# A change to a kernel

A Trainium2 kernel in raw Bass. Each change is traced through the code before it is run; then its result is given, and at the end why.

## The inputs

From the reference program:

~~~python
D_MODEL = 1024
BATCH = 1
SEQ = 512
DEPTH = 1
DEC_BATCH = 8
DEC_SEQ = 1
PAST_LEN = 256
PAGE_SIZE = 128
D_HEAD = 64
A_GROUPS = 3
A_HEADS = 4
A_WINDOWS = (128, 512, 2048)
A_DILATIONS = (1, 4, 16)
B_HEADS = 8
B_LOGIT_OFFSET = -6.0
D_FF = 2816
Q_BLOCK = 128
ALIBI_MAX_EXP = 8.0
RMS_EPS = 1e-6
kernel_name = 'hybrid_dilated_stickbreak_macaron_step'
_drawn_inputs = setup_inputs
def setup_inputs(seed: int = 0) -> dict:
    key = jax.random.key(seed)
    ks = iter(jax.random.split(key, 32))
    f32 = jnp.float32
    def normal(shape, scale):
        return scale * jax.random.normal(next(ks), shape, f32)
    def gain():
        return 1.0 + normal((DEPTH, D_MODEL), 0.05)
    n_pages = PAST_LEN // PAGE_SIZE
    n_used = DEC_BATCH * n_pages
    n_phys = (5 * n_used + 3) // 4
    wa = A_GROUPS * A_HEADS * D_HEAD
    wb = B_HEADS * D_HEAD
    w_in_cols = 3 * wa + 3 * wb + 2 * D_MODEL
    inputs = {}
    inputs['x_prompt'] = normal((BATCH, SEQ, D_MODEL), 1.0)
    inputs['x_sample'] = normal((DEC_BATCH, DEC_SEQ, D_MODEL), 1.0)
    inputs['cache_a1_kv'] = normal((DEPTH, DEC_BATCH, min(A_WINDOWS[0], PAST_LEN), 2, A_HEADS, D_HEAD), 1.0)
    inputs['cache_a2_kv'] = normal((DEPTH, DEC_BATCH, min(A_WINDOWS[1], PAST_LEN), 2, A_HEADS, D_HEAD), 1.0)
    inputs['cache_a3_kv'] = normal((DEPTH, DEC_BATCH, min(A_WINDOWS[2], PAST_LEN), 2, A_HEADS, D_HEAD), 1.0)
    inputs['cache_b_kv'] = normal((DEPTH, n_phys, PAGE_SIZE, 2, B_HEADS, D_HEAD), 1.0)
    perm = jax.random.permutation(next(ks), n_phys)
    inputs['page_table'] = perm[:n_used].reshape(DEC_BATCH, n_pages).astype(jnp.int32)
    inputs['g_ffn1_pre'] = gain()
    inputs['g_ffn1_post'] = gain()
    inputs['w1_gate'] = normal((DEPTH, D_MODEL, D_FF), D_MODEL ** -0.5)
    inputs['w1_up'] = normal((DEPTH, D_MODEL, D_FF), D_MODEL ** -0.5)
    inputs['w1_down'] = normal((DEPTH, D_FF, D_MODEL), D_FF ** -0.5)
    inputs['g_mix_pre'] = gain()
    inputs['g_mix_post'] = gain()
    inputs['w_in'] = normal((DEPTH, D_MODEL, w_in_cols), D_MODEL ** -0.5)
    inputs['b_sb'] = B_LOGIT_OFFSET + normal((DEPTH, B_HEADS), 0.5)
    inputs['p_a'] = normal((DEPTH, A_HEADS * D_HEAD, D_MODEL), (A_HEADS * D_HEAD) ** -0.5)
    inputs['p_b'] = normal((DEPTH, wb, D_MODEL), wb ** -0.5)
    inputs['w_o'] = normal((DEPTH, D_MODEL, D_MODEL), D_MODEL ** -0.5)
    inputs['g_ffn2_pre'] = gain()
    inputs['g_ffn2_post'] = gain()
    inputs['w2_gate'] = normal((DEPTH, D_MODEL, D_FF), D_MODEL ** -0.5)
    inputs['w2_up'] = normal((DEPTH, D_MODEL, D_FF), D_MODEL ** -0.5)
    inputs['w2_down'] = normal((DEPTH, D_FF, D_MODEL), D_FF ** -0.5)
    return inputs
def setup_inputs(seed=0):
    import zlib
    import numpy as np
    out = dict(_drawn_inputs(seed))
    spreads = {}
    factors = {'g_ffn2_post': 3.739}
    for name, (base, spread) in spreads.items():
        noise = np.random.default_rng([zlib.crc32(name.encode()), seed]).standard_normal(out[name].shape)
        drawn = base * np.exp(spread * noise) if base else spread * noise
        out[name] = __import__('jax').numpy.asarray(drawn.astype(out[name].dtype))
    for name, factor in factors.items():
        out[name] = (out[name] * factor).astype(out[name].dtype)
    return out
~~~

## The kernel

This version passes the check below. Parts that the changes do not touch are left out, as marked.

~~~python
from contextlib import ExitStack
import concourse.bass as bass
from concourse import mybir
F32 = mybir.dt.float32
F32R = mybir.dt.float32r
I32 = mybir.dt.int32
ALU = mybir.AluOpType
ACT = mybir.ActivationFunctionType
AX = mybir.AxisListType
P = 128
D = 1024
KD = D // P
SEQ = 512
NB = SEQ // P
DEC = 8
T = SEQ + DEC
G = 2
TG = T // G
FF = 2816
CW = 256
CH = KD * CW
# ... lines 22 to 24 left out
KC = -(-KF // KD)
DH = 64
AG, AH, BH = 3, 4, 8
# ... lines 28 to 32 left out
FAR = 1e30
FFN1, QKV, GA, GB, PA, PB, WO, FFN2 = 0, 34, 49, 53, 57, 58, 60, 64
CHUNKS = 98
R_FFN1, R_QKV, R_GA, R_GB, R_PA, R_PB, R_WO, R_FFN2 = 0, 26, 41, 45, 49, 53, 57, 61
def slope(g, h):
    return 2.0 ** (-8.0 * (g * AH + h + 1) / (AG * AH))
class Placed:
    def __init__(self, nc, at):
        self.nc, self.at = nc, at
    def __call__(self, name, shape, dt=F32):
# ... lines 43 to 45 left out
        t = self.nc.alloc_sbuf_tensor_at(name, shape, dt, offset=self.at)
        self.at += -(-n // 32) * 32
        return t
def step_program(nc, w_stream, x_t, gains_in, b_rows, consts, sample_bias, ka_cache, va_cache1,
# ... lines 50 to 52 left out
    perm = Placed(nc, base)
    h = perm("h", [P, KD, T])
    w_hi = perm("w_hi", [P, 2, CH], F32R)
    w_lo = perm("w_lo", [P, 2, CH], F32R)
    raw = perm("raw", [P, 2, CH])
# ... lines 58 to 64 stand in the diff
    stat = perm("stat", [P, 16])
    warm = perm("warm", [P, 1])
    tmp = perm("tmp", [P, 2, TG])
    sqa = perm("sqa", [P, 4, TG])
    sqb = perm("sqb", [P, 2, TG])
    acc = perm("acc", [P, G, TG])
# ... lines 71 to 77 stand in the diff
    hid_lo = ffn("hid_lo", [P, KF, T], F32R)
    sg = ffn("sg", [P, 4, TG])
    mix = Placed(nc, R)
    oa_hi = mix("oa_hi", [P, 2, T], F32R)
    oa_lo = mix("oa_lo", [P, 2, T], F32R)
    q_a = mix("q_a", [P, 6, T])
    k_a = mix("k_a", [P, 6, T])
    v_a = mix("v_a", [P, NB, WA])
    vt = mix("vt", [P, 2, T])
    v_self = mix("v_self", [DEC, WA])
    k_self = mix("k_self", [P, 6, DEC])
    qz_a = mix("qz_a", [P, 6, DEC, AH])
    qz_b = mix("qz_b", [P, 4, DEC, BH])
# ... lines 91 to 93 left out
    tri = mix("tri", [P, P])
    work = mix.at
    sc = mix("sc", [P, 2, 768])
    p_t = mix("p_t", [P, 2, 768])
    q_b = mix("q_b", [P, 4, T])
    k_b = mix("k_b", [P, 4, T])
    v_b = mix("v_b", [P, NB, WB])
    spare = mix.at
    late = Placed(nc, R + 8320)
    ob_hi = late("ob_hi", [P, 4, T], F32R)
    ob_lo = late("ob_lo", [P, 4, T], F32R)
    gate_a = late("gate_a", [P, KD, T])
    m_at = late.at
    ring = [late(f"ring{i}", [P, 512]) for i in range(3)] + [Placed(nc, spare)("ring3", [P, 512])]
    late = Placed(nc, work)
    beta = late("beta", [P, 2, 512])
# ... lines 110 to 113 left out
    va_1 = values("va_1", [P, DEC, 256])
    va_23 = values("va_23", [83, DEC, 256])
    blocks = ring + [Placed(nc, work + 2048 * i)(f"block{i}", [P, 512]) for i in range(8)]
    s_a = Placed(nc, R + 54784)("s_a", [P, 2, 211])
    flat = lambda t: t[:, :, :].rearrange("p a b -> p (a b)")
    s_beta = flat(sqa)[:, 0:512].rearrange("p (r k) -> p r k", r=2)
    s_keep = flat(sqa)[:, 512:1024].rearrange("p (r k) -> p r k", r=2)
    s_suffix = flat(tmp)[:, 0:514].rearrange("p (r k) -> p r k", r=2)
    pt_a = flat(acc)[:, 0:512].rearrange("p (n c) -> p n c", c=P)
    pt_b = flat(root)[:, 0:512].rearrange("p (n c) -> p n c", c=P)
    folded = [flat(tmp)[:, 0:512], flat(sqa)[:, 0:512], flat(sqa)[:, 512:1024]]
    end = Placed(nc, m_at)
    m_hi = end("m_hi", [P, KD, T], F32R)
    m_lo = end("m_lo", [P, KD, T], F32R)
    gate_b = end("gate_b", [P, KD, T])
    assert dist1 is not None and max(ffn.at, spare + 2048, end.at) <= nc.sbuf_usable_end
    sqh = [sqb[:, 0, :], sqb[:, 1, :], sqa[:, 0, :], sqa[:, 1, :]]
    m_tmp = [tmp[:, 0, :], tmp[:, 1, :], sqb[:, 0, :], sqb[:, 1, :]]
    psum = [nc.alloc_psum_tensor(f"bank{i}", [P, 512], F32) for i in range(8)]
    bank = psum[0:4]
    sum_post, sum_pre = psum[4:6], psum[6:8]
    s1, s2, tb, ob = psum[4:8]
    ctx = ExitStack()
# ... lines 137 to 143 stand in the diff
        hi_made = sem("hi_made")
        lo_made = sem("lo_made")
        part_used = sem("part_used")
# ... lines 147 to 152 left out
        post_summed = sem("post_summed")
# ... lines 154 to 209 left out
        pool_own = sem("pool_own")
# ... lines 211 to 221 left out
        def tg(g):
            return slice(g * TG, (g + 1) * TG)
# ... lines 224 to 227 left out
        def sample_columns(dst, r=None):
# ... lines 229 to 231 left out
        def wait_chunk_used(eng, n):
            if n < FFN1 + 2 * UPS:
                eng.wait_ge(full[3], R_FFN1 + n - FFN1 + 1)
            elif n < QKV:
# ... lines 236 to 240 left out
            elif n < PA:
                eng.wait_ge(full[3], R_QKV + n - QKV + 1)
# ... lines 243 to 269 left out
        def _(sp):
            def load(n, slot, size=CH):
                src = w_stream[n] if isinstance(n, int) else w_stream[bass.ds(n, 1)].rearrange("a p c -> (a p) c")
                sp.dma_start(raw[:, slot, 0:size], src[:, 0:size]).then_inc(raw_in[slot], 16)
            def load_next(n):
# ... lines 275 to 277 left out
                start = FFN1 if n < QKV else FFN2
                down = n - start - 2 * UPS
                short = down >= 0 and (n < QKV or n >= FFN2) and down % KC == KC - 1
                load(n, n % 2, (KF - KD * (KC - 1)) * CW if short else CH)
            def ffn_loads(n0):
                with sp.Fori(0, UPS - 1) as i:
                    for s in range(2):
                        sp.wait_ge(lo_made, n0 + 2 * i + 1 + s)
# ... lines 286 to 308 stand in the diff
            def store_k(c):
                sp.wait_ge(read[3], R_QKV + c + 1)
                if c == 3:
                    sp.dma_start(ka1_t, k_a[:, 0:2, SEQ - P:T]).then_inc(ka_out, 16)
# ... lines 313 to 318 left out
            def store_v_sample(n, c):
                sp.wait_ge(read[3], R_QKV + c + 1)
                sp.dma_start(vs_t[:, 2 * n:2 * n + 2, :], vt[:, :, SEQ:T]).then_inc(vs_out, 16)
# ... lines 322 to 331 left out
            for n in range(QKV + 2, GB):
                load_next(n)
                c = n - QKV - 3
# ... lines 335 to 369 left out
            sp.dma_start(s_a[:, :, :].rearrange("p r k -> p (r k)"), sample_bias).then_inc(s_bias, 16)
# ... lines 371 to 406 left out
        def _(pool):
# ... lines 408 to 455 left out
            pool.wait_ge(full[3], R_QKV)
            pool.memset(qz_a[:], 0.0).then_inc(pool_own, 1)
            pool.memset(qz_b[:], 0.0).then_inc(pool_own, 1)
            los(QKV + 4, QKV + 5)
            los(QKV + 5, QKV + 8)
            pool.wait_ge(read[3], R_QKV + 6)
            pool.tensor_copy(k_self[:], k_a[:, :, SEQ:T]).then_inc(pool_own, 1)
            los(QKV + 8, QKV + 13)
            los(QKV + 13, GB + 1)
            pool.wait_ge(pool_own, 3)
            for b in range(DEC):
# ... lines 467 to 469 left out
                for g, col in enumerate((128, 193, 210)):
                    dst = ring[b % 4][:, 0:422].rearrange("p (t k) -> p t k", t=2)
                    pool.tensor_copy(dst[:, :, col], k_self[:, 2 * g:2 * g + 2, b]).then_inc(self_in, 1)
# ... lines 473 to 482 left out
        def _(act):
            def hi_copy(slot):
                act.activation(w_hi[:, slot, :], raw[:, slot, :], ACT.Copy).then_inc(hi_made, 1)
            def hi(n):
# ... lines 487 to 492 left out
            def hi_by_halves(n):
                act.wait_ge(raw_in[n % 2], 16 * (n // 2 + 1))
                if n >= 2:
                    wait_chunk_used(act, n - 2)
                half = CH // 2
                act.activation(w_hi[:, n % 2, 0:half], raw[:, n % 2, 0:half], ACT.Copy).then_inc(hi_half, 1)
                act.activation(w_hi[:, n % 2, half:CH], raw[:, n % 2, half:CH], ACT.Copy).then_inc(hi_made, 1)
            def square_h(q, g):
                for t in range(KD):
# ... lines 502 to 508 left out
                    act.activation(sqh[t % 4], h[:, t, tg(g)], ACT.Square).then_inc(h_sq, 1)
# ... lines 510 to 540 left out
            def boundary(p, r0, n, read_out):
# ... lines 542 to 548 left out
                hi(n)
# ... lines 550 to 552 left out
                if p < 2:
                    take_root(sum_pre, h_summed, 16 * (p + 1) + 8, 0)
                square_out(p, r0, DNS - 1, 3)
                hi(n + 1)
                if p < 2:
                    u_top(p + 1, 0)
                take_root(sum_post, post_summed, 2 * p + 2, 1)
# ... lines 560 to 564 left out
            def ffn_up(n0, r0):
                hi_by_halves(n0 + 2)
                hi(n0 + 3)
# ... lines 568 to 574 left out
            def outputs(p, r0, n0, kc, read_out):
                for r in range(DNS - 2 if p == 1 else DNS - 1):
                    n = n0 + kc * r
                    for j in range(kc - 1):
                        hi(n + j + 2)
                    for b in range(4):
                        square_out(p, r0, r, b)
                    (hi_by_halves if p == 1 and r == 1 else hi)(n + kc + 1)
                    if r == 0:
                        warm_sqrt()
                if p != 1:
                    hi_by_halves(n0 + kc * DNS - 1)
                boundary(p, r0, n0 + kc * DNS, read_out)
            def project_out(c, b):
                g, t = divmod(b, 2)
                act.wait_ge(full[b], R_QKV + c + 1)
                kind, j = (c // 3, c % 3) if c < 9 else ((c - 9) // 2, (c - 9) % 2)
                if kind == 2:
                    v = c - 6 if c < 9 else c - 10
                    if b == 0 and v:
                        act.wait_ge(v_turned, 3 * v if v < 4 else 11)
                        act.wait_ge(vs_out, 16 * v)
                    dst, scale = vt[:, t, tg(g)], 1.0
                else:
                    dst = ((q_a, k_a) if c < 9 else (q_b, k_b))[kind][:, 2 * j + t, tg(g)]
                    scale = SCALE if kind == 0 else 1.0
# ... lines 601 to 608 stand in the diff
            u_top(0, 0)
            take_root(sum_pre, h_summed, 16, 1)
            hi(1)
# ... lines 612 to 615 left out
            outputs(0, R_FFN1 + 2 * UPS, FFN1 + 2 * UPS, KC, lambda b: project_out(0, b))
            def spread_q(dst, src, tiles, r):
                act.wait_ge(read[3], r)
                for half in range(2):
                    rows = slice(64 * half, 64 * half + 64)
# ... lines 621 to 633 stand in the diff
            def a_expo(u):
                act.wait_ge(a_max, u + 1)
                act.activation(sc[:, u % 2, :], sc[:, u % 2, :], ACT.Exp, bias=stat[:, 2 + u % 2:3 + u % 2],
                               accum_out=stat[:, 4 + u % 2:5 + u % 2]).then_inc(a_exp, 1)
            def a_top(u):
# ... lines 639 to 645 stand in the diff
                if u + 1 < 16:
                    a_expo(u + 1)
                for j in m2_pieces(u):
                    project_out(9 + j // 4, j % 4)
# ... lines 650 to 652 left out
                act.activation(p_t[:, u % 2, 0:512], tb[:], ACT.Copy).then_inc(a_pt_act, 1)
                for j in m2_pieces(u):
                    if j % 4 == 3:
                        hi(QKV + 9 + j // 4 + 2)
                if u == 8:
                    spread_q(qz_b, q_b, 4, R_QKV + 11)
            a_top(14)
            a_top(15)
            def b_sigmoid(w):
# ... lines 662 to 666 left out
                act.activation(beta[:, w % 2, 0:n], (s1, s2)[w % 2][:, 0:n], ACT.Sigmoid,
                               bias=bias_b[:, hd:hd + 1]).then_inc(b_beta, 1)
            def b_top(w):
# ... lines 670 to 672 left out
                act.activation(ob_hi[po:po + 64, hd // 2, i * P:(i + 1) * P], ob[po:po + 64, 0:P],
                               ACT.Copy).then_inc(b_hi, 1)
            def gate_out(dst, r0, j):
                c, b = divmod(j, 4)
                act.wait_ge(full[b], r0 + c + 1)
                act.activation(dst[:, 2 * c + b % 2, tg(b // 2)], out_of(b), ACT.Sigmoid).then_inc(read[b], 1)
# ... lines 679 to 689 left out
            for w in range(32):
# ... lines 691 to 700 left out
                act.activation(w_t[:, w % 2, 0:n], tb[:, 0:n], ACT.Copy).then_inc(b_wt, 1)
# ... lines 702 to 707 left out
            def fold_copy(x, src):
                act.activation(folded[x], src[:], ACT.Copy).then_inc(fold_copied, 1)
            def fold_top(x, src, dst, n):
                act.wait_ge(fold_turned, x + 1)
                for half in range(2):
                    rows = slice(64 * half, 64 * half + 64)
                    act.activation(dst[rows], fold_view(src, n)[rows, :, :, :, half], ACT.Copy).then_inc(s_hi, 1)
            for j in range(16):
# ... lines 716 to 721 left out
                if j == 7:
                    act.wait_ge(s_turned, 1)
                    turned = tb[:].rearrange("p (r n c) -> p r n c", r=2, n=2)
                    dst = pt_a.rearrange("p (r n) c -> p r n c", r=2)
                    act.activation(dst[:, :, 0, :], turned[:, :, 0, :], ACT.Copy).then_inc(s_pt, 1)
                    act.activation(dst[0:83, :, 1, :], turned[0:83, :, 1, :], ACT.Copy).then_inc(s_pt, 1)
# ... lines 728 to 731 left out
                if j == 11:
                    act.wait_ge(s_turned, 2)
                    act.activation(pt_b.rearrange("p n c -> p (n c)"), ob[:], ACT.Copy).then_inc(s_pt, 1)
# ... lines 735 to 748 left out
            def m_round(x):
                act.wait_ge(m_sum, x + 1)
                r, b = divmod(x, 4)
                act.activation(m_hi[:, 2 * r + b % 2, tg(b // 2)], m_tmp[x % 4], ACT.Copy).then_inc(m_top, 1)
# ... lines 753 to 760 left out
        def _(dve):
# ... lines 762 to 781 left out
            def h_of(p, g, between=None):
# ... lines 783 to 786 left out
                for s in range(2):
                    part = f[:, 2 * s:2 * s + 2, tg(g)]
                    dve.tensor_tensor(part, part, rinv[:, g:g + 1, :].to_broadcast([P, 2, TG]), ALU.mult)
# ... lines 790 to 792 left out
                for s in range(4):
                    if s >= 2:
                        dve.wait_ge(f_scaled, 2 * (2 * p + g) + s - 1)
                    part = h[:, 2 * s:2 * s + 2, tg(g)]
                    dve.tensor_tensor(part, part, f[:, 2 * s:2 * s + 2, tg(g)], ALU.add).then_inc(h_ready, 1)
            def take_out(p, r, b):
                g, t = divmod(b, 2)
                dve.wait_ge(post_sq, out_at(p, r, b) + 1)
                dve.tensor_scalar(f[:, 2 * r + t, tg(g)], out_of(b), gain[:, 2 * p + 1, 2 * r + t:2 * r + t + 1],
                                  None, ALU.mult).then_inc(read[b], 1)
                if r == 0 and t == 0:
                    dve.tensor_copy(acc[:, g, :], sqa[:, b, :]).then_inc(acc_added, 1)
                else:
                    dve.tensor_tensor(acc[:, g, :], acc[:, g, :], sqa[:, b, :], ALU.add).then_inc(acc_added, 1)
                drain()
            def outputs(p):
# ... lines 809 to 821 left out
                if p < 2:
                    u_low(p + 1, 0, range(KD // 2))
                take_out(p, DNS - 1, 3)
                if p < 2:
                    u_low(p + 1, 0, range(KD // 2, KD))
# ... lines 827 to 830 left out
            def ffn_up(r0):
                with dve.Fori(0, UPS) as i:
                    for b in range(4):
# ... lines 834 to 837 left out
                        drain()
                        top = hid_hi[:, bass.ds(2 * i + t, 1), tg(g)].rearrange("p a c -> p (a c)")
                        dve.tensor_copy(top, x)
# ... lines 841 to 846 stand in the diff
                dve.tensor_scalar(gain[:, site, :], gain[:, site, :], 0.5, None, ALU.mult).then_inc(consts_ready, 1)
            for g in range(G):
                u_scale(0, g)
# ... lines 850 to 852 left out
            def place_v(n):
                dst = v_a[:, :, n * 256:(n + 1) * 256] if n < 3 else v_b[:, :, (n - 3) * 256:(n - 2) * 256]
                c = 3 * n if n < 4 else 11
                for t in range(2):
                    dve.wait_ge(v_turned, c + t + 1)
                    dve.tensor_copy(dst[:, :, t * P:(t + 1) * P],
                                    (tb, ob)[t][:].rearrange("p (k c) -> p k c", k=NB)).then_inc(v_placed, 1)
            def place_v_samples(n):
                dve.wait_ge(v_turned, 3 * n + 3)
                dve.tensor_copy(v_self[:, n * 256:(n + 1) * 256], tb[0:DEC, 0:256]).then_inc(v_placed, 1)
            for n in range(2):
                place_v(n)
                place_v_samples(n)
            dve.wait_ge(mix_in, 64)
            def a_bias(u):
                r, hd = divmod(u, AH)
                x = sc[:, u % 2, :]
# ... lines 870 to 872 left out
                for g, (dst, src, dist) in enumerate(((x[:, 0:512], s1[:], dist1[:, 3 - r:515 - r]),
                                                      (x[:, 512:640], s2[:, 0:P], dist2[:]),
                                                      (x[:, 640:768], s2[:, P:2 * P], dist3[:]))):
                    dve.scalar_tensor_tensor(dst, dist, -slope(g, hd), src, ALU.mult, ALU.add).then_inc(a_biased, 1)
# ... lines 877 to 881 left out
            def a_norm(u):
# ... lines 883 to 885 left out
                dve.tensor_scalar(sc[:, u % 2, :], sc[:, u % 2, :], stat[:, 6 + u % 2:7 + u % 2], None,
                                  ALU.mult).then_inc(a_prob, 1)
            def a_low(u):
# ... lines 889 to 891 left out
                dve.tensor_tensor(oa_lo[po:po + 64, t, r:SEQ:4], ob[po:po + 64, 0:P],
                                  oa_hi[po:po + 64, t, r:SEQ:4].bitcast(F32), ALU.subtract).then_inc(a_lo, 1)
            a_bias(0)
            for u in range(16):
                if u == 0:
                    place_v(2)
                a_norm(u)
                if u == 0:
# ... lines 900 to 909 stand in the diff
                dve.tensor_copy(p_t[:, u % 2, 512:768], s2[:, 256:512]).then_inc(a_pt_dve, 1)
            a_low(14)
            a_low(15)
            def b_chain(w):
                i = w % NB
                n = (i + 1) * P
                x = beta[:, w % 2, 0:n]
                dve.wait_ge(b_beta, w + 1)
                dve.tensor_tensor(x[:, n - P:n], x[:, n - P:n], tri[:], ALU.mult)
# ... lines 919 to 925 left out
            def b_low(w):
# ... lines 927 to 929 left out
                dst = slice(i * P, (i + 1) * P)
                dve.tensor_tensor(ob_lo[po:po + 64, hd // 2, dst], ob[po:po + 64, 0:P],
                                  ob_hi[po:po + 64, hd // 2, dst].bitcast(F32), ALU.subtract).then_inc(b_lo, 1)
# ... lines 933 to 935 left out
            place_v(4)
# ... lines 937 to 949 left out
            dve.tensor_tensor(s_a[:], s_a[:], s1[:, 0:422].rearrange("p (r k) -> p r k", r=2), ALU.add)
            drain()
            dve.tensor_reduce(stat[:, 8:10], s_a[:], AX.X, ALU.max)
# ... lines 953 to 957 left out
            for r in range(2):
                dve.tensor_scalar(s_a[:, r, :], s_a[:, r, :], stat[:, 14 + r:15 + r], None,
# ... lines 960 to 967 left out
            dve.tensor_tensor(s_beta, s_beta, s_suffix[:, :, 1:257], ALU.mult).then_inc(s_prob, 1)
# ... lines 969 to 977 left out
            for x in range(16):
                r, b = divmod(x, 4)
                g, t = divmod(b, 2)
                part = gate_a[:, 2 * r + t, tg(g)]
# ... lines 982 to 984 left out
            def m_low(x):
                r, b = divmod(x, 4)
                where = (slice(None), 2 * r + b % 2, tg(b // 2))
# ... lines 988 to 990 left out
            for x in range(16):
                r, b = divmod(x, 4)
                where = (slice(None), 2 * r + b % 2, tg(b // 2))
# ... lines 994 to 1004 left out
        def _(pe):
            def product(b, slot, kw, k, cols, x_hi, x_lo, kx, first, last):
# ... lines 1007 to 1009 left out
                hi_x, lo_x = x_hi[:, kx, tg(g)], x_lo[:, kx, tg(g)]
# ... lines 1011 to 1016 left out
            def u_item(slot, b, r, q=None, part=None, sums=None):
                if part != 1:
                    pe.wait_ge(read[b], r)
                for k in {None: range(KD), 0: range(KD // 2), 1: range(KD // 2, KD)}[part]:
                    if q is not None and b % 2 == 0:
                        pe.wait_ge(u_made, 16 * q + 8 * (b // 2) + k + 1)
                    if sums is not None and k == KD // 2 + 1:
                        sums()
                    mm = product(b, slot, KD, k, tile_cols(b), u_hi, u_lo, k, k == 0, k == KD - 1)
                if part != 0:
                    mm.then_inc(full[b], 1)
# ... lines 1028 to 1041 stand in the diff
                u_item(n % 2, 0, r, q, sums=lambda: sum_out(q - 1, 1))
                u_item(n % 2, 1, r, q)
                pe.wait_ge(lo_made, n + 2)
# ... lines 1045 to 1062 left out
            def down_item(slot, b, r, kc, sums=None):
                if kc == 0:
                    pe.wait_ge(read[b], r)
                ks = min(KD, KF - KD * kc)
                for k in range(ks):
                    if k == ks // 2 and sums is not None:
                        sum_out(sums, 0)
                    mm = product(b, slot, KD, k, tile_cols(b), hid_hi, hid_lo, KD * kc + k,
                                 kc == 0 and k == 0, kc == KC - 1 and k == ks - 1)
                if kc == KC - 1:
                    mm.then_inc(full[b], 1)
                elif b == 3:
                    mm.then_inc(part_used, 1)
            def down_waits(p, n, kc):
                pe.wait_ge(lo_made, n + 1)
                made = 4 * UPS * (0 if p == 0 else 1)
                pe.wait_ge(hid_made, made + min(2 * KD * (kc + 1), 4 * UPS))
            def ffn_down(p, n0, r0):
# ... lines 1081 to 1094 left out
                down_item(0, 2, r1 + 1, KC - 2, sums=p)
                down_item(0, 3, r1 + 1, KC - 2)
                down_item(1, 2, r1 + 1, KC - 1)
# ... lines 1098 to 1104 stand in the diff
            ffn_down(0, FFN1 + 2 * UPS, R_FFN1 + 2 * UPS)
            def turn_v(n):
                r = R_QKV + (6 + n if n < 3 else 10 + n)
                pe.wait_ge(read[3], r + 1)
                for t in range(2):
                    if n == 4:
                        pe.wait_ge((a_pt_act, a_lo)[t], 16)
                    elif n == 3:
                        pe.wait_ge((a_pt_act, a_lo)[t], 13 - t)
                    elif n:
# ... lines 1115 to 1126 stand in the diff
                t, po = hd // 2, 64 * (hd % 2)
                rows = slice(po, po + 64)
                if u:
                    pe.wait_ge(a_biased, 3 * u)
                    pe.wait_ge(a_pt_dve, u - 1)
                pe.matmul(s1[:], q_a[rows, t, r:SEQ:4], k_a[rows, t, 0:SEQ], start=True, stop=True)
                pe.matmul(s2[:, 0:P], q_a[rows, 2 + t, r:SEQ:4], k_a[rows, 2 + t, r:SEQ:4], start=True, stop=True)
# ... lines 1134 to 1139 stand in the diff
                    u_item((QKV + c) % 2, b, R_QKV + c)
                    if b == 0 and c > 6:
                        turn_v(c - 7)
                    if b == 1 and c > 6:
                        turn_v_samples(c - 7)
                    if b == 2 and c == 8:
                        pe.wait_ge(read[3], R_QKV + 6)
                        a_scores(0)
            def a_turn(u):
                pe.wait_ge(a_prob, u + 1)
                pe.wait_ge(a_pt_act, u)
                pe.wait_ge(v_placed, 9 + 2 * (u >= 13))
# ... lines 1152 to 1158 stand in the diff
                po = 64 * (hd % 2)
                pe.wait_ge(a_pt_act, u + 1)
                pe.wait_ge(a_pt_dve, u + 1)
                pe.wait_ge(a_lo, u)
                for n in range(6):
                    g, blk = (0, n) if n < 4 else (n - 3, r)
                    col = g * 256 + hd * DH
                    mm = pe.matmul(ob[po:po + 64, 0:P], v_a[:, blk, col:col + DH], p_t[:, u % 2, n * P:(n + 1) * P],
                                   start=n == 0, stop=n == 5)
                mm.then_inc(a_out, 1)
            for u in range(16):
                if u + 1 < 16:
                    a_scores(u + 1)
                for j, part in (divmod(x, 2) for x in range(3 * u, 3 * u + 3)):
                    if j % 4 == 0 and part == 0:
                        pe.wait_ge(lo_made, QKV + 9 + j // 4 + 1)
                    u_item((QKV + 9 + j // 4) % 2, j % 4, R_QKV + 9 + j // 4, part=part)
# ... lines 1176 to 1198 left out
                pe.matmul((s1, s2)[w % 2][:, 0:n], q_b[po:po + 64, t, i * P:n], k_b[po:po + 64, t, 0:n],
                          start=True, stop=True).then_inc(b_scored, 1)
            def b_turn(w):
# ... lines 1202 to 1208 stand in the diff
                po = 64 * (hd % 2)
                pe.wait_ge(b_wt, w + 1)
                pe.wait_ge(b_lo, w)
                for n in range(i + 1):
                    mm = pe.matmul(ob[po:po + 64, 0:P], v_b[:, n, hd * DH:(hd + 1) * DH],
                                   w_t[:, w % 2, n * P:(n + 1) * P], start=n == 0, stop=n == i)
                mm.then_inc(b_out, 1)
# ... lines 1216 to 1229 left out
            def sample_keys_a(x):
# ... lines 1231 to 1233 left out
                for g, (k0, k1) in enumerate(((0, 129), (129, 194), (194, 211))):
                    for t in range(2):
                        mm = pe.matmul(s1[row:row + AH, rnd * 211 + k0:rnd * 211 + k1], qz_a[:, 2 * g + t, x, :],
                                       slot[:, t * 211 + k0:t * 211 + k1], start=t == 0, stop=t == 1)
                mm.then_inc(ring_used, 1)
            def sample_keys_b(y):
                pe.wait_ge(ring_in[y % 4] if y >= 8 else page_in[y], 16 * (y // 4 + 1) if y >= 8 else 16)
                slot = ring[y % 4] if y >= 8 else blocks[4 + y]
                b, pgi = divmod(y, 2)
                row, col = 32 * (b % 4), (b // 4) * 256 + pgi * P
                for t in range(4):
                    mm = pe.matmul(s2[row:row + BH, col:col + P], qz_b[:, t, b, :], slot[:, t * P:(t + 1) * P],
                                   start=t == 0, stop=t == 3)
                mm.then_inc(ring_used if y >= 8 else page_used, 1)
            def sample_turn_a():
# ... lines 1249 to 1263 stand in the diff
                for t in range(2):
                    cols = slice(row + 2 * t, row + 2 * t + 2)
                    out = s1[row:row + 2, (2 * t + rnd) * P:(2 * t + rnd + 1) * P]
                    pe.matmul(out, pt_a[:, 2 * rnd, cols], va_1[:, b, t * P:(t + 1) * P], start=True, stop=False)
                    mm = pe.matmul(out, pt_a[0:83, 2 * rnd + 1, cols], va_23[:, b, t * P:(t + 1) * P],
                                   start=False, stop=True)
                if b == DEC - 1:
                    mm.then_inc(va_used, 1)
            def sample_values_b(b):
# ... lines 1273 to 1281 left out
                for t in range(4):
                    cols = slice(row + 2 * t, row + 2 * t + 2)
                    for n in range(2):
                        mm = pe.matmul((s2, ob)[rnd][row:row + 2, t * P:(t + 1) * P], pt_b[:, 2 * rnd + n, cols],
                                       blocks[(2 * b + n) % 12][:, t * P:(t + 1) * P], start=n == 0, stop=n == 1)
                        if b < 2 and t == 3:
                            mm.then_inc(ring_used, 1)
                if b % 4 == 3:
                    mm.then_inc(sb_out, 1)
# ... lines 1291 to 1297 stand in the diff
            y = 0
            for j in range(2, 16):
                gate_item(16 + j)
# ... lines 1301 to 1303 left out
                elif j < 9:
                    for _ in range(3 if j < 8 else 4):
# ... lines 1306 to 1317 left out
                if j == 12:
                    fold_turn(0, tb)
# ... lines 1320 to 1326 left out
            for x in range(16):
# ... lines 1328 to 1332 left out
                for k in range(2):
                    mm = product(b, PA % 2, 2, k, slice(col, col + P), oa_hi, oa_lo, k, k == 0, k == 1)
                mm.then_inc(full[b], 1)
            for x in range(16):
# ... lines 1337 to 1343 left out
                for k in range(4):
                    mm = product(b, n % 2, 4, k, slice(col, col + P), ob_hi, ob_lo, k, k == 0, k == 3)
                mm.then_inc(full[b], 1)
            def wo_item(r, b, sums=False):
                pe.wait_ge(read[b], R_WO + r)
                for k in range(KD):
                    if r == 0:
                        pe.wait_ge(m_made, 4 * (k // 2) + 2 * (b // 2) + k % 2 + 1)
                    if k == KD // 2 and sums:
                        sum_out(1, 0)
                    mm = product(b, (WO + r) % 2, KD, k, tile_cols(b), m_hi, m_lo, k, k == 0, k == KD - 1)
                mm.then_inc(full[b], 1)
# ... lines 1356 to 1367 left out
def _chunk(w, rows, cols):
    import numpy as np
    k = (rows.stop - rows.start) // P
    c = w[rows, cols].reshape(k, P, cols.stop - cols.start).transpose(1, 0, 2).reshape(P, -1)
    if c.shape[1] < CH:
        c = np.concatenate([c, np.zeros((P, CH - c.shape[1]), c.dtype)], axis=1)
    return c
def _stream(gate, up, down, w_in, p_a, p_b, w_o, gate2, up2, down2):
    import numpy as np
# ... lines 1377 to 1390 left out
    return np.stack(chunks)
def _tables():
    import numpy as np
    a = np.arange(P)[:, None]
    d1 = 4 * a - (np.arange(515)[None, :] - 3)
    d1 = np.where((d1 >= 0) & (d1 <= P), d1, FAR)
    d = 4 * (a - np.arange(P)[None, :])
# ... lines 1398 to 1404 stand in the diff
    bias = np.zeros((P, 2, 211), np.float32)
    for j in range(4):
        for hd in range(AH):
            bias[32 * j + hd] = [-slope(g, hd) * x for g, x in zip(group, dist)]
    return consts, bias.reshape(P, 422)
def kernel(x_prompt, x_sample, cache_a1_kv, cache_a2_kv, cache_a3_kv, cache_b_kv, page_table,
           g_ffn1_pre, g_ffn1_post, w1_gate, w1_up, w1_down, g_mix_pre, g_mix_post, w_in, b_sb,
           p_a, p_b, w_o, g_ffn2_pre, g_ffn2_post, w2_gate, w2_up, w2_down):
    import numpy as np
    import concourse.bacc as bacc
    from concourse.bass_utils import run_bass_kernel_spmd
    n = {k: np.asarray(v) for k, v in locals().items() if k not in ("np", "bacc", "run_bass_kernel_spmd")}
    x = np.concatenate([n["x_prompt"][0], n["x_sample"][:, 0]], axis=0)
    gains = np.stack([n[k][0] for k in ("g_ffn1_pre", "g_ffn1_post", "g_mix_pre", "g_mix_post", "g_ffn2_pre",
                                        "g_ffn2_post")])
    b_rows = n["b_sb"][0]
    consts, sample_bias = _tables()
    gap = np.zeros((DEC, 1, AH * DH), np.float32)
    rows = [c[0][:, ::s] for c, s in ((n["cache_a1_kv"], 1), (n["cache_a2_kv"], 4), (n["cache_a3_kv"], 16))]
    keys = [r[:, :, 0].reshape(DEC, -1, AH * DH) for r in rows]
    vals = [r[:, :, 1].reshape(DEC, -1, AH * DH) for r in rows]
    ka = np.concatenate([keys[0], gap, keys[1], gap, keys[2], gap], axis=1)
    ka = ka.reshape(DEC, 211, 2, P).transpose(0, 3, 2, 1).reshape(DEC, P, 422)
# ... lines 1428 to 1430 left out
    arrays = {
        "w_stream": _stream(*(n[k][0] for k in ("w1_gate", "w1_up", "w1_down", "w_in", "p_a", "p_b", "w_o",
                                                "w2_gate", "w2_up", "w2_down"))),
        "x_t": x.reshape(T, KD, P).transpose(2, 1, 0),
        "gains_in": gains.reshape(6, KD, P).transpose(2, 0, 1),
        "b_rows": np.concatenate([np.tile(b_rows, (P, 1)), np.tile(b_rows, P // BH)[:, None]], axis=1),
        "consts": consts,
# ... lines 1438 to 1440 left out
        "va_cache2": np.concatenate([vals[1], vals[2]], axis=1).transpose(1, 0, 2),
# ... lines 1442 to 1445 left out
    outs = {
        "y_t": (P, KD, T), "ka1_t": (P, 2, P + DEC), "ka2_t": (P, 2, T), "ka3_t": (P, 2, T), "kb_t": (P, 4, T),
        "va1_o": (P, 256), "va2_o": (P, NB, 256), "va3_o": (P, NB, 256), "vb_o": (P, NB, 512), "vs_t": (P, 10, DEC),
    }
    nc = bacc.Bacc("TRN2", target_bir_lowering=False, num_devices=1)
    arrays = {k: np.ascontiguousarray(v) for k, v in arrays.items()}
# ... lines 1452 to 1455 left out
    o = {k: np.asarray(o[k]) for k in outs}
# ... lines 1457 to 1473 left out
~~~

## The check

Each version is built for the chip and then run in the instruction-level simulator with its race detector on. The run must end, and the outputs must be finite and agree with the reference within bounds. A version can fail by a data race, a semaphore race, a deadlock, NaN or inf, wrong values, a read of memory that it has not written, or a refusal by the build. The simulator fills memory that was never written with NaN and refuses most reads of bytes that still belong to an earlier tile. The race detector takes semaphore waits and drains, with what follows from them, as order. Queue order serves between TensorE's matmuls and transposes, except in the row-tile case below; on another engine it does not order a compute instruction's write after an earlier compute instruction's read, whatever the distance. It also counts as data races, when nothing orders them, two engines on one PSUM bank and 32-partition quadrant, reads included; two matmuls from different row tiles of one tiling mode into one bank and quadrant; and two Pool instructions in which different Q7 cores both read or both write the same 16 partitions, the cores being counted from each operand's start partition. A wait on an engine's compute instruction covers its earlier compute instructions. Most reads of SBUF or PSUM bytes last written under another tensor's name are refused, padding included.

## Change 1, to the kernel above

~~~diff
--- before.py
+++ after.py
@@ -58,7 +58,8 @@
     u_hi = perm("u_hi", [P, KD, T], F32R)
     f = Placed(nc, perm.at)("f", [P, KD, T])
     u_lo = perm("u_lo", [P, KD, T], F32R)
-    cst = perm("cst", [P, 2 * P])
+    ident = perm("ident", [P, P])
+    ones = perm("ones", [P, P])
     gain = perm("gain", [P, 6, KD])
     bias_b = perm("bias_b", [P, BH + 1])
     eps = perm("eps", [P, 1])
@@ -71,7 +72,6 @@
     root = perm("root", [P, G, TG])
     rinv = perm("rinv", [P, G, TG])
     pg = perm("pg", [P, 2 * DEC], I32)
-    ident, ones = cst[:, 0:P], cst[:, P:2 * P]
     R = perm.at
     ffn = Placed(nc, R)
     hid_hi = ffn("hid_hi", [P, KF, T], F32R)
@@ -137,7 +137,8 @@
     def sem(name):
         return ctx.enter_context(nc.semaphore(name))
     with ctx:
-        cst_in = sem("cst_in")
+        ident_in = sem("ident_in")
+        ones_made = sem("ones_made")
         const_in = sem("const_in")
         x_in = [sem(f"x_in{i}") for i in range(8)]
         raw_in = [sem("raw_in0"), sem("raw_in1")]
@@ -286,23 +287,22 @@
                         load(n0 + 2 * i + 2 + s, s)
                 for n in range(n0 + 2 * UPS, n0 + 2 * UPS + DNS * KC):
                     load_next(n)
+            load(0, 0)
             for g in range(G):
                 for s in range(4):
                     part = (slice(None), slice(2 * s, 2 * s + 2), tg(g))
                     sp.dma_start(h[part], x_t[part]).then_inc(x_in[4 * g + s], 16)
-                    if g == 0 and s == 0:
-                        sp.dma_start(cst[:], consts[:, 0:2 * P]).then_inc(cst_in, 16)
                 if g == 0:
-                    load(0, 0)
                     sp.dma_start(gain[:], gains_in).then_inc(const_in, 16)
                     sp.dma_start(bias_b[:], b_rows).then_inc(const_in, 16)
                     sp.dma_start(pg[0:1, :], pages).then_inc(const_in, 16)
+                    sp.dma_start(ident[:], consts[:, 0:P]).then_inc(ident_in, 16)
             load(1, 1)
             ffn_loads(FFN1)
             load_next(QKV)
             load_next(QKV + 1)
             sp.wait_ge(full[3], R_QKV)
-            at = 2 * P
+            at = P
             for table, width in ((dist1, 515), (dist2, P), (dist3, P), (tri, P)):
                 sp.dma_start(table[:, 0:width], consts[:, at:at + width]).then_inc(mix_in, 16)
                 at += width
@@ -601,8 +601,8 @@
                 act.activation(dst, out_of(b), ACT.Copy, scale=scale).then_inc(read[b], 1)
             act.wait_ge(consts_ready, 1)
             warm_sqrt()
+            hi_by_halves(0)
             square_h(0, 0)
-            hi_by_halves(0)
             take_root(sum_pre, h_summed, 8, 0)
             square_h(0, 1)
             act.wait_ge(consts_ready, 3)
@@ -621,13 +621,6 @@
                     for i in range(tiles):
                         hd = 2 * (i % 2 if tiles == 6 else i) + half
                         act.activation(dst[rows, i, :, hd], src[rows, i, SEQ:T], ACT.Copy).then_inc(qz_made, 1)
-            for c in range(9):
-                for b in range(4 if c else 0):
-                    project_out(c, b)
-                if c == 3:
-                    act.wait_ge(pool_own, 2)
-                    spread_q(qz_a, q_a, 6, R_QKV + 3)
-                (hi if c else hi_by_halves)(QKV + c + 2)
             def a_where(u):
                 r, hd = divmod(u, AH)
                 return r, hd // 2, 64 * (hd % 2)
@@ -639,7 +632,15 @@
                 r, t, po = a_where(u)
                 act.wait_ge(a_out, u + 1)
                 act.activation(oa_hi[po:po + 64, t, r:SEQ:4], ob[po:po + 64, 0:P], ACT.Copy).then_inc(a_hi, 1)
-            a_expo(0)
+            for c in range(9):
+                for b in range(4 if c else 0):
+                    project_out(c, b)
+                if c == 3:
+                    act.wait_ge(pool_own, 2)
+                    spread_q(qz_a, q_a, 6, R_QKV + 3)
+                if c == 8:
+                    a_expo(0)
+                (hi if c else hi_by_halves)(QKV + c + 2)
             for u in range(16):
                 if u >= 2:
                     a_top(u - 2)
@@ -841,6 +842,7 @@
                         drain()
                         low = hid_lo[:, bass.ds(2 * i + t, 1), tg(g)].rearrange("p a c -> p (a c)")
                         dve.tensor_tensor(low, x, top.bitcast(F32), ALU.subtract).then_inc(hid_made, 1)
+            dve.memset(ones[:], 1.0).then_inc(ones_made, 1)
             dve.memset(eps[:], EPS).then_inc(consts_ready, 1)
             dve.wait_ge(const_in, 48)
             for site in (1, 5):
@@ -900,10 +902,10 @@
                     place_v_samples(2)
                 if u >= 2:
                     a_low(u - 2)
+                if u == 13:
+                    place_v(3)
                 if u + 1 < 16:
                     a_bias(u + 1)
-                if u == 13:
-                    place_v(3)
                 dve.wait_ge(a_turned, u + 1)
                 if u >= 2:
                     dve.wait_ge(a_out, u - 1)
@@ -1028,14 +1030,14 @@
             def sum_h(q, g):
                 for t in range(KD):
                     pe.wait_ge(h_sq, 16 * q + 8 * g + t + 1)
-                    pe.matmul(sum_pre[g][:, 0:TG], ones, sqh[t % 4], start=t == 0,
+                    pe.matmul(sum_pre[g][:, 0:TG], ones[:], sqh[t % 4], start=t == 0,
                               stop=t == KD - 1).then_inc(h_summed, 1)
             def sum_out(p, g):
                 pe.wait_ge(acc_added, out_at(p, DNS - 1, 2 * g + 1) + 1)
-                pe.matmul(sum_post[g][:, 0:TG], ones, acc[:, g, :], start=True, stop=True).then_inc(post_summed, 1)
+                pe.matmul(sum_post[g][:, 0:TG], ones[:], acc[:, g, :], start=True, stop=True).then_inc(post_summed, 1)
             def keep_clock(n):
                 for t in range(n):
-                    pe.matmul(sum_post[0][:, 0:TG], ones, h[:, t % KD, tg(0)], start=True, stop=True)
+                    pe.matmul(sum_post[0][:, 0:TG], ones[:], h[:, t % KD, tg(0)], start=True, stop=True)
             def first_chunks(q, n, r):
                 keep_clock(7)
                 pe.wait_ge(lo_made, n + 1)
@@ -1098,7 +1100,9 @@
                 if p < 2:
                     sum_h(p + 1, 0)
                 down_item(1, 3, r1 + 1, KC - 1)
-            pe.wait_ge(cst_in, 16)
+            pe.wait_ge(ones_made, 1)
+            for _ in range(17):
+                pe.matmul(sum_post[0][:, 0:P], ones[:], ones[:], start=True, stop=True)
             sum_h(0, 0)
             sum_h(0, 1)
             ffn_up(0, FFN1, R_FFN1)
@@ -1115,12 +1119,12 @@
                         pe.wait_ge(v_placed, 3 * n)
                     for blk in range(NB):
                         src = vt[:, t, blk:SEQ:4] if n in (1, 2) else vt[:, t, blk * P:(blk + 1) * P]
-                        mm = pe.transpose((tb, ob)[t][:, blk * P:(blk + 1) * P], src, ident)
+                        mm = pe.transpose((tb, ob)[t][:, blk * P:(blk + 1) * P], src, ident[:])
                     mm.then_inc(v_turned, 1)
             def turn_v_samples(n):
                 pe.wait_ge(v_placed, 3 * n + 1)
                 for t in range(2):
-                    mm = pe.transpose(tb[0:DEC, t * P:(t + 1) * P], vt[:, t, SEQ:T], ident)
+                    mm = pe.transpose(tb[0:DEC, t * P:(t + 1) * P], vt[:, t, SEQ:T], ident[:])
                 mm.then_inc(v_turned, 1)
             def a_scores(u):
                 r, hd = divmod(u, AH)
@@ -1134,6 +1138,7 @@
                 pe.matmul(s2[:, P:2 * P], q_a[rows, 4 + t, r:SEQ:4], k_a[rows, 4 + t, r:SEQ:4], start=True,
                           stop=True).then_inc(a_scored, 1)
             first_chunks(1, QKV, R_QKV)
+            pe.wait_ge(ident_in, 16)
             for c in range(2, 9):
                 pe.wait_ge(lo_made, QKV + c + 1)
                 for b in range(4):
@@ -1152,7 +1157,7 @@
                 pe.wait_ge(a_biased, 3 * min(u + 2, 16))
                 for n in range(6):
                     dst = tb[:, n * P:(n + 1) * P] if n < 4 else s2[:, (n - 2) * P:(n - 1) * P]
-                    mm = pe.transpose(dst, sc[:, u % 2, n * P:(n + 1) * P], ident)
+                    mm = pe.transpose(dst, sc[:, u % 2, n * P:(n + 1) * P], ident[:])
                 mm.then_inc(a_turned, 1)
             def a_apply(u):
                 r, hd = divmod(u, AH)
@@ -1202,7 +1207,7 @@
                 pe.wait_ge(b_weight, w + 1)
                 pe.wait_ge(b_wt, w)
                 for n in range(w % NB + 1):
-                    mm = pe.transpose(tb[:, n * P:(n + 1) * P], beta[:, w % 2, n * P:(n + 1) * P], ident)
+                    mm = pe.transpose(tb[:, n * P:(n + 1) * P], beta[:, w % 2, n * P:(n + 1) * P], ident[:])
                 mm.then_inc(b_turned, 1)
             def b_apply(w):
                 hd, i = divmod(w, NB)
@@ -1249,15 +1254,15 @@
                 pe.wait_ge(s_prob, 2)
                 pe.wait_ge(b_wt, 32)
                 for r in range(2):
-                    pe.transpose(tb[:, 2 * r * P:(2 * r + 1) * P], s_a[:, r, 0:P], ident)
-                    mm = pe.transpose(tb[0:83, (2 * r + 1) * P:(2 * r + 2) * P], s_a[:, r, P:211], ident)
+                    pe.transpose(tb[:, 2 * r * P:(2 * r + 1) * P], s_a[:, r, 0:P], ident[:])
+                    mm = pe.transpose(tb[0:83, (2 * r + 1) * P:(2 * r + 2) * P], s_a[:, r, P:211], ident[:])
                 mm.then_inc(s_turned, 1)
             def sample_turn_b():
                 pe.wait_ge(s_prob, 3)
                 pe.wait_ge(b_lo, 32)
                 for n in range(4):
                     r, pgi = divmod(n, 2)
-                    mm = pe.transpose(ob[:, n * P:(n + 1) * P], s_beta[:, r, pgi * P:(pgi + 1) * P], ident)
+                    mm = pe.transpose(ob[:, n * P:(n + 1) * P], s_beta[:, r, pgi * P:(pgi + 1) * P], ident[:])
                 mm.then_inc(s_turned, 1)
             def sample_values_a(b):
                 row, rnd = 32 * (b % 4), b // 4
@@ -1291,7 +1296,7 @@
             def fold_turn(x, dst):
                 pe.wait_ge(fold_copied, x + 1)
                 for n in range(4):
-                    mm = pe.transpose(dst[:, n * P:(n + 1) * P], folded[x][:, n * P:(n + 1) * P], ident)
+                    mm = pe.transpose(dst[:, n * P:(n + 1) * P], folded[x][:, n * P:(n + 1) * P], ident[:])
                 mm.then_inc(fold_turned, 1)
             pe.wait_ge(s_zero, 2)
             pe.wait_ge(qz_made, 20)
@@ -1398,7 +1403,7 @@
     d2 = np.where(d >= 0, d, FAR)
     d3 = np.where((d >= 0) & (d % 16 == 0), d, FAR)
     tri = (np.arange(P)[None, :] < a).astype(np.float64)
-    consts = np.concatenate([np.eye(P), np.ones((P, P)), d1, d2, d3, tri], axis=1).astype(np.float32)
+    consts = np.concatenate([np.eye(P), d1, d2, d3, tri], axis=1).astype(np.float32)
     dist = [128.0 - np.arange(128), [0.0], 256.0 - 4.0 * np.arange(64), [0.0], 256.0 - 16.0 * np.arange(16), [0.0]]
     group = np.repeat([0, 0, 1, 1, 2, 2], [len(x) for x in dist])
     dist = np.concatenate(dist)
~~~

### Trace

1. The hunks in order.
 - `cst` is split into `ident` and `ones`, each [P, P].
 - `cst_in` becomes `ident_in` and `ones_made`.
 - SP issues `load(0, 0)` first, loads `ident` after `pg`, and starts the tables at column P.
 - ACT runs `hi_by_halves(0)` before `square_h(0, 0)`.
 - The ACT loop over c moves below `a_top`, and `a_expo(0)` goes to c == 8, ahead of `hi(QKV + 10)`.
 - DVE gains a memset of `ones`.
 - DVE at u == 13 runs `place_v(3)` before `a_bias(14)`.
 - PE uses `ones[:]` and `ident[:]`, waits for `ones_made`, runs 17 extra matmuls into `sum_post[0]`, and waits for `ident_in` before its c loop.
 - `consts` loses its block of ones.

2. Space and table layout. One tile of 1024 bytes per partition becomes two of 512, so `R` does not move. The table is now eye (128 columns), d1 (515), d2, d3, tri. SP starts at 128 and advances by 515, 128, 128, 128, which matches the concatenation. Nothing is off here.

3. Are `ones` and `ident` written before each read? `dve.memset(ones[:], 1.0).then_inc(ones_made, 1)` precedes the eps memset and waits for nothing printed. PE's `pe.wait_ge(ones_made, 1)` stands before the 17 matmuls and `sum_h(0, 0)`. The first printed PE use of `ident` is `turn_v(0)` at c == 7, and `pe.wait_ge(ident_in, 16)` stands before that loop. One DMA increments `ident_in`, by 16, so a full count means that its data landed.

4. The 17 matmuls write columns 0:128 of psum[4] with K = 128 and M = 128, fp32 operands in SBUF and `start=True`. Does another engine touch bank 4 then? Its printed early users are `sum_out` and `keep_clock`, both on PE, and ACT's `take_root(sum_post, ...)` waits for `post_summed`, which these matmuls do not increment. All span the whole array, so no row tiles differ. The bank is free at that time.

5. Start of ACT and SP. `hi_by_halves(0)` waits for raw_in[0] >= 16, supplied by SP's first DMA. With n = 0 it skips `wait_chunk_used`. Then `square_h(0, 0)` runs while PE sums. Nothing in the load needs the squares, so the new order makes no cycle.

6. `a_expo(0)` at c == 8 waits for a_max >= 1. The increment of `a_max` is in a line left out; it belongs to the work on the scores in `a_bias(0)`. PE issues `a_scores(0)` at c == 8, b == 2, after `turn_v(1)` and `turn_v_samples(1)`. Does any of that need `hi(QKV + 10)`, which now comes later on ACT? PE's c == 8 needs lo_made for chunk QKV+8, whose high copy ACT made at c == 6. ACT's `project_out(8, 3)` needs full[3] of c == 8, so PE has already passed `a_scores(0)`. DVE's `place_v(1)` needs v_turned 4 and 5, and the samples need 6; all come by PE's c == 8, b == 1. Chunk QKV+10 is first used at j = 4, x = 8, u = 2. This move is harmless.

7. `place_v(3)` before `a_bias(14)`. For n = 3, `c = 3 * n` is 9, so it waits for v_turned >= 10 and then 11. Nine increments come from n = 0 to 2, so these two must come from `turn_v(3)`. That has r = R_QKV + 13 and begins with `pe.wait_ge(read[3], r + 1)`, so it needs read[3] >= R_QKV + 14. That increment is ACT's `project_out(13, 3)`, which is item j = 19, since c = 9 + j // 4 and b = j % 4.

8. When can ACT do item 19? PE runs parts x = 3u to 3u+2, with j, part = divmod(x, 2). Item 19 has parts x = 38 (u = 12, third) and x = 39 (u = 13, first). full[3] reaches R_QKV + 14 only after x = 39, so only in PE's trip u = 13. For comparison, trip 0 covers x = 0, 1, 2, completing j = 0; trip 15 covers 45, 46, 47, completing 22 and 23.

9. ACT's trip 13 in order: `a_top(11)`; `a_expo(14)`, which begins with `act.wait_ge(a_max, 15)`; then `project_out` for `m2_pieces(13)`; then the `a_pt_act` copy. The fifteenth `a_max` needs DVE's scores of u = 14, which `a_bias(14)` makes. With item 19 in `m2_pieces(13)`, the trip in which PE completes it, this cycle follows:
 - DVE sits in `place_v(3)` and waits for v_turned 10.
 - PE's `turn_v(3)` waits for read[3] = R_QKV + 14.
 - ACT's `project_out(13, 3)` stands behind `a_expo(14)`.
 - `a_expo(14)` waits for `a_bias(14)`, which stands behind `place_v(3)` on DVE.

10. Is another source of any of these counts possible? `m2_pieces` is left out, so its bounds need testing. A later trip than 13 is impossible in the passing code: `a_turn(13)` waits for v_placed >= 11, which includes `place_v(3)`, and DVE's trip 13 ends with `a_turned` 14. A trip of 12 would make ACT stop for PE's x = 39 before its own copy for u = 12. That cannot be excluded from the printed lines, but a piece list that follows PE's completion gives j = 18 for u = 12 and j = 19, 20 for u = 13.

11. Why the former order ran: DVE at u = 13 did `a_norm(13)`, `a_low(11)`, then `a_bias(14)`, which released `a_expo(14)` and so `project_out(13, 3)`; only then did it wait for the turned values. `a_scores(14)` needs only a_biased >= 42 and a_pt_dve >= 13, both from trip 12. So `a_bias(14)` was independent of item 19 and could go first. The swap takes away exactly that release.

12. Weighing. The setup hunks and the moved `a_expo(0)` close. The swap at u == 13 makes DVE wait on ACT work that waits on DVE's next block, on every schedule, unless the unprinted piece list puts item 19 in trip 12. The forecast is that the engines stop in the attention loop at u = 13.

Verdict before the run: it deadlocks (chance of passing: 7 in 100).

### Result

The version deadlocked.

~~~text
DeadlockException: Deadlock detected!
simulate(): machine quiescent with 15 timeline(s) still parked — deadlock:
  Core 0: ACT waits for DVE, DVE waits for PE, PE waits for ACT.
  The program has branches, so an instruction said to be still to come may never run.
  Core 0: ACT is stuck at I-1609 (Activation, kernel.py:629): a_max (Sem147) is 14 and must be >= 15. DVE I-2868 (TensorScalarPtr, kernel.py:882) woul
~~~

## Trying a fix

Step 9 of the trace found this fault. The message's a_max at 14, needed at 15, is ACT's `a_expo(14)` at kernel.py:629; DVE waits for PE and PE for ACT, as in that cycle. The message is cut within its DVE sentence.

~~~diff
--- before.py
+++ after.py
@@ -903,8 +903,8 @@
                 if u >= 2:
                     a_low(u - 2)
+                if u + 1 < 16:
+                    a_bias(u + 1)
                 if u == 13:
                     place_v(3)
-                if u + 1 < 16:
-                    a_bias(u + 1)
                 dve.wait_ge(a_turned, u + 1)
                 if u >= 2:
~~~

With `a_bias(14)` first, `a_expo(14)` gets its fifteenth `a_max`, ACT reaches `project_out(13, 3)`, PE turns the values and `place_v(3)` ends before DVE waits for `a_turned` 14. This restores the order that passed. The new setup, the 17 matmuls and the early `a_expo(0)` stay. The run got past all of them to u = 13, but the code after it, with `ident` as its own tile, has not run yet; its reads and table offsets close, so the remaining risk is small. Chance of passing: 93 in 100.

The patched version passed the check.

The run confirms that `a_bias(14)` ahead of `place_v(3)` ends the deadlock, and that the code after u = 13 completes; no chip ran the patched version. The patch cures the fault and gives up only the early `place_v(3)`. ACT's `a_expo(u + 1)` could perhaps follow the projections instead; that is untested, and lines that it would depend on are left out. The other hunks passed together; no run tested any of them alone.

## Why change 1 failed

The deciding rule, from the code and the message, is that each engine here meets its waits in program order. Before the change, `a_bias(14)` stood ahead of `place_v(3)` and needed nothing from item 19, so ACT's projection was released before DVE waited for its result. A chip would hang too (not run): the Trainium skill's page on debugging hangs lists unsatisfiable semaphore waits as a cause.

The trace in hindsight. Steps 7 to 9 decided it, and they hold. The counts recompute: 3 × 3 = 9, 19 = 4 × 4 + 3, c = 13, x = 38 and 39 in trips 12 and 13, 3 × 14 = 42.

Steps 6 and 9 rested on unprinted lines for the increment of `a_max`, and step 10 for `m2_pieces`. PE's call of `turn_v(3)` is left out too, and the message says only that PE waits for ACT, so that PE stands at the wait on `read[3]` is inferred. The result bears out both readings: with ACT parked at `a_expo(14)` in a cycle with DVE and PE, item 19 was not taken in trip 12, and step 10 had ruled out a trip after 13. The patched version keeps the moved `a_expo(0)` and the other hunks, and it passes, so together they bring no fault that the check finds.

To carry over. When a block with a wait moves ahead of another block on the same engine, follow its wait back through every engine and see whether some producer stands behind a wait that the overtaken block was to satisfy. Count semaphore values to find the trip in which this happens.
